# A change to a kernel

A Trainium2 kernel in raw Bass. Each change is traced through the code before it is run; then its result is given, and at the end why.

## The inputs

From the reference program:

~~~python
D_MODEL = 1024
BATCH = 1
SEQ = 512
DEPTH = 2
N_MIXERS = 2
N_GLA_LAYERS = (DEPTH + 1) // 2
N_SWA_LAYERS = DEPTH // 2
GLA_HEADS = 4
GLA_DK = D_MODEL // 2
GLA_DV = D_MODEL
GLA_HK = GLA_DK // GLA_HEADS
GLA_HV = GLA_DV // GLA_HEADS
GLA_GATE_RANK = 16
GLA_GATE_NORMALIZER = 16.0
GLA_CHUNK = 64
GLA_IN = 2 * GLA_DK + 2 * GLA_DV + GLA_GATE_RANK
SWA_HEAD_DIM = 64
SWA_Q_HEADS = D_MODEL // SWA_HEAD_DIM
SWA_GROUP = 8
SWA_KV_HEADS = SWA_Q_HEADS // SWA_GROUP
SWA_WINDOW = 128
SWA_BLOCK = SWA_WINDOW
SWA_IN = (SWA_Q_HEADS + 2 * SWA_KV_HEADS) * SWA_HEAD_DIM
D_FF = 4 * D_MODEL
NORM_EPS = 1e-6
DEPTH_2 = 1
CONV_CH = D_MODEL
CONV_WIDTH = 31
N_HEADS = 16
HEAD_DIM = 64
ATTN_DIM = N_HEADS * HEAD_DIM
DILATION_GROUPS = ((128, 1), (512, 4), (2048, 16))
ATTN_BLOCK = 128
D_FF_2 = 2816
FFN_CONV_WIDTH = 3
EPS = 1e-6
SPLITS = (2 * CONV_CH, 2 * CONV_CH + ATTN_DIM, 2 * CONV_CH + 2 * ATTN_DIM, 2 * CONV_CH + 3 * ATTN_DIM)
_drawn_inputs = setup_inputs
def setup_inputs(seed=0):
    out = dict(first_inputs(seed))
    for name, value in second_inputs(seed + 1).items():
        if name != "x":
            out[name + "_2"] = value
    return out
def setup_inputs(seed=0):
    import zlib
    import numpy as np
    out = dict(_drawn_inputs(seed))
    spreads = {}
    factors = {'gla_b_gate_up': 8.0,
     'swa_sinks': 7.848,
     'gate_b_2': 8.0,
     'conv_b_2': 8.0,
     'conv_norm_g_2': 3.541,
     'q_norm_g_2': 8.0,
     'k_norm_g_2': 8.0,
     'ffn_conv_b_2': 7.807}
    for name, (base, spread) in spreads.items():
        noise = np.random.default_rng([zlib.crc32(name.encode()), seed]).standard_normal(out[name].shape)
        drawn = base * np.exp(spread * noise) if base else spread * noise
        out[name] = __import__('jax').numpy.asarray(drawn.astype(out[name].dtype))
    for name, factor in factors.items():
        out[name] = (out[name] * factor).astype(out[name].dtype)
    return out
~~~

## The kernel

This version passes the check below. Parts that the changes do not touch are left out, as marked.

~~~python
from contextlib import ExitStack
import numpy as np
import concourse.bass as bass
from concourse import mybir
from concourse.alu_op_type import AluOpType as A
F32 = mybir.dt.float32
F32R = mybir.dt.float32r
AF = mybir.ActivationFunctionType
AX = mybir.AxisListType
T = 512
D = 1024
DC = D // 128
# ... lines 13 to 23 left out
    at = 0
# ... lines 25 to 38 left out
        at, n = CONST_AT[name]
# ... lines 40 to 62 left out
        self.ap, self.n, self.wh, self.wl, self.freed = ap, n, wh, wl, freed
class Dry:
    def wait_ge(self, sem, value):
        pass
    def then_inc(self, sem, by):
        pass
# ... lines 69 to 72 left out
class Kit:
    def __init__(self, m, d, units, at, value):
        self.m, self.d, self.units, self.at = m, d, units, at
        self.sems, self.count, self.value = {}, {}, value
        self.free = [None] * 8
        self.cut = {}
    def ring(self, *banks, begin=0):
        self.banks, self.taken = banks, begin
    def bank(self):
        self.taken += 1
        return self.banks[(self.taken - 1) % len(self.banks)]
    def mark(self, name, *key, by=1):
        self.count[name] = self.count.get(name, 0) + by
        self.value[(name,) + key] = self.count[name]
        return self.sems.get(name), by
    def also(self, name, *key):
        self.value[(name,) + key] = self.count[name]
    def on(self, name, *key):
        if not self.sems:
            return None, 1
        return self.sems[name], self.value[(name,) + key]
def plan(m, d):
    units, at, holds = [], {}, [None] * SPLIT
    state = {"taken": 0}
    def add(name, tiles, n=DC, extra=None, freed=None):
        at[name] = len(units)
# ... lines 99 to 132 left out
    ups = [d["up2"][j // 2 + FC2 * (j % 2)] for j in range(2 * FC2)]
# ... lines 134 to 141 left out
def memory(nc):
    m = Memory()
    at = [(nc.sbuf_base + 31) // 32 * 32]
# ... lines 145 to 154 left out
    at[0] = (at[0] + 511) // 512 * 512
    m.X = place("X", [128, 4, D])
    m.HH = place("HH", [128, DC, T], F32R)
    m.HL = place("HL", [128, DC, T], F32R)
# ... lines 159 to 163 left out
    m.MT = over("MT", [128, 4, D], rows)
# ... lines 165 to 171 left out
    gains = at[0]
    m.GAIN = place("GAIN", [128, 2, D])
    at[0] = gains + 8704
# ... lines 175 to 222 left out
    m.psum = nc.alloc_psum_tensor("ps", [128, 4096], F32)
    m.ps = [m.psum[:, i * 512:(i + 1) * 512] for i in range(8)]
    return m
def pair(m, b, n=1024):
    return m.psum[:, b * 512:b * 512 + n]
def tile(t):
    return slice(t * 128, t * 128 + 128)
def col(m, what, t):
    at = {"post": 0, "pre": 4, "post_root": 8, "pre_root": 12}[what] + t
    return m.SMALL[:, at:at + 1]
def eps(m):
    return m.SMALL[:, 54:55]
def cst(m, name):
    at, n = CONST_AT[name]
    return m.CONST[:, at:at + n]
def par(m, name, a=0, n=None):
    at, size = PAR_AT[name]
    return m.PAR[:, at + a:at + a + (size if n is None else n)]
POST_OF = {"mlp0": "post_mix0", "mix1": "post_mlp0", "mlp1": "post_mix1", "in2": "post_mlp1"}
def rows_done(u, n, t):
    return ("rows", u + n - 1, t) if t < 3 else ("unit", u + n - 1)
# ... lines 244 to 264 left out
ATT_KEYS = [(0, 128), (0, 256), (0, 384), (0, 512)]
ATT_PLACE = [0, 128, 384, 768]
ATT_GROUPS = [[0, 1], [2], [3]]
ATT_TURNS = [[(0, 0), (0, 1), (0, 2), (0, 3)], [(1, 1), (1, 2), (1, 3)], [(2, 2), (2, 3), (3, 3)]]
ATT_COLS = [512, 384, 384]
ATT_BANKS = [(1, 4), (2, 5), (3, 6)]
ATT_TURN_BANKS = [(1, 4, 2), (5, 6, 3)]
# ... lines 272 to 277 stand in the diff
    for c in range(c0, x.n if c1 is None else c1):
        wh, wl = x.wh[:, c * 128:(c + 1) * 128], x.wl[:, c * 128:(c + 1) * 128]
        if c == 0:
            e.wait_ge(*k.on("wlo", u))
            if k.free[b]:
                e.wait_ge(*k.on(*k.free[b]))
        for ready in need(c) if need else []:
            e.wait_ge(*k.on(*ready))
        e.matmul(ps, wh, hi[:, c, cols], start=c == 0, stop=False)
        e.matmul(ps, wh, lo[:, c, cols], start=False, stop=False)
        y = e.matmul(ps, wl, hi[:, c, cols], start=False, stop=c == x.n - 1)
        if used and c < x.n - 1:
            y.then_inc(*k.mark(used, c))
        if c == x.n - 1 and h:
            y.then_inc(*k.mark("unit", u))
            k.free[b] = (ev, u)
            k.value["bank", u] = b
def tokens(e, k, u, n, hi, lo, c0, t, b, ev, need=None, begin=True, end=True, halves=(0, 1)):
    m = k.m
    for c in range(n):
        x = k.units[u + c]
        if t == 0:
            e.wait_ge(*k.on("wlo", u + c))
        if begin and c == 0:
            for f in halves:
                if k.free[b + f]:
                    e.wait_ge(*k.on(*k.free[b + f]))
        for ready in need(c0 + c) if need else []:
            e.wait_ge(*k.on(*ready))
        xh, xl = hi[:, c0 + c, tile(t)], lo[:, c0 + c, tile(t)]
        first, last = begin and c == 0, end and c == n - 1
        for f in halves:
            w = slice(f * 512, f * 512 + 512)
            e.matmul(m.ps[b + f], xh, x.wh[:, w], start=first, stop=False)
            e.matmul(m.ps[b + f], xl, x.wh[:, w], start=False, stop=False)
            y = e.matmul(m.ps[b + f], xh, x.wl[:, w], start=False, stop=last)
        if t == 3:
            y.then_inc(*k.mark("unit", u + c))
        elif last:
            y.then_inc(*k.mark("rows", u + c, t))
        if last:
# ... lines 319 to 348 stand in the diff
        between(2)
    part(0, 4, 4)
    if between:
        between(3)
    part(1, 4, 4)
    part(2, 0, 4)
    t_turn(e, k, tag, 0)
    part(2, 4, 4)
    part(3, 0, 2)
    t_turn(e, k, tag, 1)
    part(3, 2, 6)
    t_turn(e, k, tag, 2)
def t_ends_early(e, k, u, hi, lo, tag, ev, need, between):
    def part(t, c, n, b):
        tokens(e, k, u + c, n, hi, lo, c, t, b, (ev, tag, t), need, c == 0, c + n == 8)
# ... lines 364 to 374 left out
    t_turn(e, k, tag, 0)
    part(3, 0, 4, 0)
    t_turn(e, k, tag, 1)
    part(3, 4, 4, 0)
    t_turn(e, k, tag, 2)
def t_four(e, k, u, hi, lo, b, b3, need):
    for c in range(DC):
        for j in range(3):
            product(e, k, u + j, hi, lo, 2, b + j, need, c0=c, c1=c + 1)
    product(e, k, u + 3, hi, lo, 2, b3, need)
def t_gla(e, k):
    m, ps = k.m, k.m.ps
    u = k.at["gla_in"]
    hi, lo = m.HH, m.HL
    ident = cst(m, "ident")
    def decays(h):
# ... lines 391 to 394 left out
        for t in range(4):
            x = e.matmul(ps[b][:, t * 128:(t + 1) * 128], m.LA[:, t, h * 128:(h + 1) * 128], cst(m, "cum"),
                         start=True, stop=True)
        x.then_inc(*k.mark("cum", h))
        k.free[b] = ("dec2", h)
# ... lines 400 to 405 left out
        k.free[6] = ("ke", h)
# ... lines 407 to 415 left out
        k.free[b] = ("ev", u + j)
# ... lines 417 to 432 left out
    def intra(t):
# ... lines 434 to 437 left out
        for h in range(4):
            side, col = slice(64 * (h % 2), 64 * (h % 2) + 64), h // 2 * 256
# ... lines 440 to 447 left out
    def inter(n):
        b = GLA_O[n % 2]
        e.wait_ge(*k.on("st", n - 1, 3))
        for h in range(4):
            side, col = slice(64 * (h % 2), 64 * (h % 2) + 64), h // 2 * 256
# ... lines 453 to 455 left out
        k.free[b] = ("o", n)
# ... lines 457 to 467 left out
        k.free[2] = ("og", t, 1)
        k.free[3] = ("og", t, 3) if t > 1 else ("oraw", t)
# ... lines 470 to 498 left out
    for p in range(8):
        q, t = p // 4, p % 4
        tokens(e, k, v + 4 * q, 4, hi, lo, 4 * q, t, 2 * (p % 2), (("va", "v")[q], q, t))
# ... lines 502 to 506 left out
    k.ring(0, 1)
    for j in range(7):
        product(e, k, g + j, hi, lo, 2, k.bank(), ev="ae")
        if j == 0:
            scores()
        elif j % 2:
# ... lines 513 to 520 left out
    b = k.bank()
    product(e, k, g + 7, hi, lo, 2, b, ev="ae", c1=5, used="gused")
# ... lines 523 to 526 left out
    product(e, k, g + 7, hi, lo, 2, b, ev="ae", c0=5)
    inter(7)
    t_ends(e, k, k.at["gla_out"], hi, lo, 0, "mlp0", "sc", lambda t: lambda c: [("hlo", "o", t, c // 4)], turn_o,
           (0, 4, 2, 0))
def t_mlp(e, k, layer):
    m, at = k.m, k.at
    tag, then = ("mlp0", "mix1") if layer == 0 else ("mlp1", "in2")
    def ups(u, n):
        for j in range(n):
            product(e, k, u + j, m.HH, m.HL, 2, k.bank())
    def downs(o):
        for q in range(2):
            u = at[f"down{layer}{o}"] + 4 * q
            for t in range(4):
# ... lines 541 to 549 stand in the diff
        k.ring(*range(6))
        if part:
            ups(at[f"up{layer}{part}"], 8)
    t_ends(e, k, at[f"down{layer}3"], m.HIDH, m.HIDL, 8, then, "mv", lambda t: lambda c: [("hid", layer, 16 + c)])
def t_swa(e, k):
    m, ps = k.m, k.m.ps
    u = k.at["swa_in"]
    def set_v():
        e.wait_ge(*k.on("ae", u + 1))
        e.wait_ge(*k.on(*k.free[7]))
        for t in range(4):
            x = e.transpose(ps[7][:, t * 128:(t + 1) * 128], m.WQ[:, 7, t * 128:(t + 1) * 128], cst(m, "ident"))
        x.then_inc(*k.mark("wvt"))
        k.free[7] = ("wv",)
    def score(p):
        e.wait_ge(*k.on("ae", u + 2 + p))
        e.wait_ge(*k.on("ae", u))
        for g, group in enumerate(SWA_GROUPS):
# ... lines 568 to 580 left out
    def turn(i):
        for g in range(2):
# ... lines 583 to 585 left out
            for j, blk in SWA_TURNS[g]:
                c = SWA_PLACE[blk] + j * 128 - SWA_KEYS[blk][0]
                x = e.transpose(ps[b][:, f:f + 128], m.PW[:, i % 4, c:c + 128], cst(m, "ident"))
# ... lines 589 to 591 left out
    def out(p):
        e.wait_ge(*k.on("wv"))
        e.wait_ge(*k.on(*k.free[7]))
        for j, f in ((0, 0), (2, 256), (1, 512), (3, 768)):
            n = min(256, 512 - 128 * j)
            for s in range(2):
                i, half = 2 * p + s, slice(64 * s, 64 * s + 64)
                e.wait_ge(*k.on("ptv" if s and j % 2 else "pta", "w", i, j % 2))
                x = e.matmul(ps[7][half, 128 * j:128 * j + n], m.WV[:, j, half], m.PTW[:, s, f:f + n], start=j == 0,
                             stop=j == 3, skip_group_check=True)
# ... lines 602 to 608 stand in the diff
        tokens(e, k, w + c, n, m.WOH, m.WOL, c, 0, 0, None, lambda c: [("wol", c)], c == 0, False, (f,))
    for p in range(8):
        if p:
            score(p)
        if p >= 2:
            out(p - 2)
        if p < 6:
            product(e, k, u + 4 + p, m.HH, m.HL, 2, 0, ev="ae", c1=4)
# ... lines 617 to 620 left out
            product(e, k, u + 4 + p, m.HH, m.HL, 2, 0, ev="ae", c0=4)
# ... lines 622 to 635 left out
    def between(n):
        if n == 0:
            out(6)
        elif n < 3:
# ... lines 640 to 642 left out
    t_ends_early(e, k, k.at["swa_out"], m.WOH, m.WOL, "mlp1", "mv", lambda c: [("wol", c)], between)
def t_second(e, k):
    m, ps, at = k.m, k.m.ps, k.at
    ident = cst(m, "ident")
    def norm_qk(c):
        for j, b in ((0, 3), (1, 6)):
            e.wait_ge(*k.on("qksq", c, j))
            e.wait_ge(*k.on(*k.free[b]))
            e.matmul(ps[b][:, :], cst(m, "blk"), m.AT2[:, j, :], start=True, stop=True).then_inc(*k.mark("blk", c, j))
            k.free[b] = ("qkln", c, j)
    def turn_v(c):
        e.wait_ge(*k.on("ev", at["qkv"] + 3 * c + 2))
        e.wait_ge(*k.on(*k.free[3]))
        for t in range(4):
            x = e.transpose(ps[3][:, t * 128:(t + 1) * 128], m.TMP[:, 0, t * 128:(t + 1) * 128], ident)
        x.then_inc(*k.mark("v2t", c))
        k.free[3] = ("v2", c)
# ... lines 660 to 675 left out
    def turn(i, g):
# ... lines 677 to 679 left out
        for j, blk in ATT_TURNS[g]:
            c = ATT_PLACE[blk] + j * 128
            x = e.transpose(ps[b][:, f:f + 128], m.P[:, i % 2, c:c + 128], ident)
            f += 128
        x.then_inc(*k.mark("turn", "a", i, g))
        k.free[b] = ("pt", "a", i, g)
# ... lines 686 to 701 left out
        k.free[7] = ("o2", p)
    def conv_norm(h):
# ... lines 704 to 707 left out
        for t in range(2):
            f = HALF[h].start + t * 128
            x = e.matmul(ps[b][:, t:t + 1], m.ACC[:, f:f + 128], cst(m, "ones")[:, 0:1], start=True, stop=True)
        x.then_inc(*k.mark("sums", h))
        k.free[b] = ("root", "conv", h)
    def spread(h):
        e.wait_ge(*k.on("dg", h))
        e.wait_ge(*k.on(*k.free[3]))
# ... lines 716 to 724 stand in the diff
        product(e, k, at["qkv"] + j, m.HH, m.HL, 2, k.bank(), ev="ev" if j == 2 else "ae")
    norm_qk(0)
    for c in range(1, 9):
        u = at["qkv"] + 3 * c
        hi, lo = m.HH, m.HL
        product(e, k, u, hi, lo, 2, 0, ev="ae", c1=2)
# ... lines 731 to 733 left out
        product(e, k, u, hi, lo, 2, 0, ev="ae", c0=2)
# ... lines 735 to 737 left out
        product(e, k, u + 1, hi, lo, 2, 0, ev="ae")
        product(e, k, u + 2, hi, lo, 2, 2, ev="ev" if c < 8 else "ae")
# ... lines 740 to 742 left out
    product(e, k, u, m.HH, m.HL, 2, 0, ev="ae")
    turns(7)
    product(e, k, u + 1, m.HH, m.HL, 2, 1, ev="ae")
    out(7)
    k.ring(0, 1, 2, begin=2)
    u = at["gate"]
    for j in range(5, 16):
        product(e, k, u + j, m.HH, m.HL, 2, k.bank(), ev="ae", used="used" if j == 15 else None)
    k.ring(0, 1, 2)
    u = at["attn_out"]
    t_four(e, k, u, m.HH, m.HL, 1, 4, lambda c: [("hlo", "attn", c)])
    conv_norm(0)
    conv_norm(1)
    for j in range(4, 8):
        product(e, k, u + j, m.HH, m.HL, 2, k.bank())
# ... lines 758 to 762 left out
    k.ring(0, 1, 2)
    for j in range(4, 8):
        product(e, k, u + j, m.OH, m.OL, 2, k.bank())
    t_ends(e, k, at["out2"], m.HH, m.HL, 0, "ffn", "x", lambda t: lambda c: [("hlo", "y", c)])
def t_ffn(e, k):
    m, at = k.m, k.at
    def ups(u, a, b):
        for j in range(a, b):
            product(e, k, u + j, m.HH, m.HL, 2, k.bank())
    def downs(o):
        for q in range(2):
            n = 2 if o == 2 and q else 4
            u = at[f"fdown{o}"] + 4 * q
# ... lines 776 to 784 stand in the diff
    ups(at["fup_b"], 0, 12)
    k.ring(0, 1, 2)
    downs(1)
    downs(2)
def tensor_program(e, k):
    t_gla(e, k)
    t_mlp(e, k, 0)
# ... lines 792 to 795 left out
def a_cut(e, k, upto):
    m = k.m
    u = k.cut.get("hi", 0)
    while u <= min(upto, len(k.units) - 1):
# ... lines 800 to 802 left out
        if x.freed:
            e.wait_ge(*k.on(*x.freed))
        e.activation(x.wh[:, 0:n], m.WR[:, u % RAW, 0:n], AF.Copy).then_inc(*k.mark("whi", u))
        u += 1
    k.cut["hi"] = u
def a_mean(e, k, where, tag, t, src, ready):
    m = k.m
    e.wait_ge(*k.on(*ready))
    e.activation(m.HL[:, :, tile(t)], src.rearrange("p (c a) -> p c a", c=8), AF.Square,
                 accum_out=col(m, where, t)).then_inc(*k.mark("ss", tag, t))
    e.wait_ge(*k.on("ss", tag, t))
# ... lines 814 to 823 stand in the diff
    def after(t):
        if post == "post_mix0":
            a_mean(e, k, "post", post, t, pair(m, k.value.get(("bank", u + 7, t), 0)), rows_done(u, 8, t))
        elif post:
            a_mean(e, k, "post", post, t, m.MT[:, t, :], ("mv", tag, t))
    def ahead(t):
        a_mean(e, k, "pre", tag, t, m.X[:, t, :], ("x", tag, t))
    a_cut(e, k, u + 7)
    if early:
# ... lines 833 to 845 left out
        ahead(1)
        after(2)
        a_cut(e, k, following)
        a_split(e, k, tag, 1)
        ahead(2)
    a_cut(e, k, following + 3)
# ... lines 852 to 857 stand in the diff
    u = k.at["gla_in"]
    v, g = k.at["gla_v"], k.at["gla_g"]
    DEC = m.SMALL[:, 16:48].rearrange("p (h n) -> p h n", h=4)
    bc, e2, e1, e3 = m.BC[:, 0, :], m.BC[:, 1, :], m.ACC[:, :], m.DG[:, :]
    mean = (m.ACC, m.RS2)
    bcv = bc.rearrange("p (n c) -> p n c", n=8)
    def log_gates():
# ... lines 865 to 867 left out
        for t in range(4):
            e.wait_ge(*k.on("la0", t))
            e.activation(m.LA[:, t, :], m.LA[:, t, :], AF.Exp, scale=-1.0).then_inc(*k.mark("la1", t))
# ... lines 871 to 873 left out
    def decays(h):
# ... lines 875 to 878 left out
        else:
            e.wait_ge(*k.on("y", "mix0", 3))
        e.activation(bc, ps[b][:, :], AF.Copy).then_inc(*k.mark("dec0", h))
        e.wait_ge(*k.on("ev", u + 5 + h))
        e.activation(e1, ps[b][:, :], AF.Exp).then_inc(*k.mark("dec1", h))
        e.activation(e2, ps[b][:, :], AF.Exp, scale=-1.0).then_inc(*k.mark("dec2", h))
# ... lines 885 to 890 left out
    def turn_k(h):
        e.wait_ge(*k.on("ket", h))
        e.activation(m.KET[:, h, :, :], ps[6][:, :].rearrange("p (t a) -> p t a", t=4), AF.Copy).then_inc(*k.mark("ke", h))
    def evac_v(t):
        b = k.value.get(("bank", v + 3, t), 0)
        e.wait_ge(*k.on(*rows_done(v, 4, t)))
        e.activation(m.V[:, t, :], pair(m, b), AF.Copy).then_inc(*k.mark("va", 0, t))
    def evac_g(j):
        e.wait_ge(*k.on("unit", g + j))
        e.activation(m.G[:, j, :], psum(k, g + j), AF.Silu).then_inc(*k.mark("ae", g + j))
# ... lines 901 to 906 left out
    def o_root(i):
        e.wait_ge(*k.on("osum", 4 * i + 3))
        e.activation(m.GROOT[:, 8 * i:8 * i + 8], m.GSUM[:, 8 * i:8 * i + 8], AF.Sqrt, bias=eps(m), scale=1.0 / 256).then_inc(
            *k.mark("oroot", i))
    def o_cut(t, q):
        e.wait_ge(*k.on("og", t, 3 if q else 1))
        e.wait_ge(*(k.on("unit", g + 7) if q else k.on("gused", 3)))
        e.activation(m.HH[:, 4 * q:4 * q + 4, tile(t)], m.G[:, 4 * q:4 * q + 4, tile(t)], AF.Copy).then_inc(
# ... lines 915 to 967 left out
def a_mlp(e, k, layer):
    m, at = k.m, k.at
    post, then = ("post_mlp0", "mix1") if layer == 0 else ("post_mlp1", "in2")
    def hidden(u, i):
# ... lines 972 to 977 left out
        e.activation(m.HIDH[:, i % 16, :], buf, AF.Copy).then_inc(*k.mark("hidh", u))
    def ups(u, i, a, n):
        for j in range(a, n):
            a_cut(e, k, u + j + 3)
            if j:
                hidden(u + j - 1, i + j - 1)
        a_cut(e, k, u + n + 3)
        hidden(u + n - 1, i + n - 1)
# ... lines 986 to 996 left out
def a_swa(e, k):
    m, ps = k.m, k.m.ps
# ... lines 999 to 1001 left out
    e.activation(bq8, par(m, "swa_bq"), AF.Copy, scale=0.125).then_inc(*k.mark("b8", 0))
    e.activation(m.SMALL[:, 55:56], par(m, "qn"), AF.Copy, scale=0.125).then_inc(*k.mark("b8", 1))
    def evac(j):
        p = psum(k, u + j)
        e.wait_ge(*k.on("unit", u + j))
        if j == 0:
            e.activation(m.WK[:, :], p, AF.Identity, bias=par(m, "swa_bk")).then_inc(*k.mark("ae", u + j))
        elif j == 1:
            e.activation(m.WQ[:, 7, :], p, AF.Identity, bias=par(m, "swa_bv")).then_inc(*k.mark("ae", u + j))
        else:
# ... lines 1012 to 1014 left out
            e.activation(m.WQ[:, j - 2, :], p, AF.Identity, bias=bq8[:, j - 2:j - 1], scale=0.125).then_inc(
                *k.mark("ae", u + j))
    def set_v():
        e.wait_ge(*k.on("wvt"))
        e.activation(m.WV[:, :, :], ps[7][:, :].rearrange("p (t f) -> p t f", t=4), AF.Copy).then_inc(*k.mark("wv"))
    def turn(i, g):
# ... lines 1021 to 1024 left out
        e.activation(m.PTW[:, i % 2, a:b], ps[(3, 6)[g]][:, 0:b - a], AF.Copy).then_inc(*k.mark("pta", "w", i, g))
# ... lines 1026 to 1035 left out
    def high(c):
        e.wait_ge(*k.on("pv", "w", 2 * c + 1))
        e.activation(m.WOH[:, c, :], ps[7][:, :], AF.Copy).then_inc(*k.mark("woh", c))
# ... lines 1039 to 1067 left out
def a_second(e, k):
    m, ps, at = k.m, k.m.ps, k.at
# ... lines 1070 to 1089 left out
    def evac_glu(j):
        if j % 2 == 0:
# ... lines 1092 to 1095 left out
            e.activation(m.AT2[:, c % 2, :], psum(k, at["glu"] + j), AF.Sigmoid).then_inc(*k.mark("ae", at["glu"] + j))
        else:
            taps.add(j // 2)
    def evac_qk(c, j):
# ... lines 1100 to 1104 left out
        e.activation(dst, psum(k, u), AF.Copy).then_inc(*k.mark("ae", u))
    def square_qk(c, j):
        dst = (m.Q2, m.K2)[j][:, c % 2, :]
        e.wait_ge(*k.on("ae", at["qkv"] + 3 * c + j))
# ... lines 1109 to 1113 left out
    def turn_v(c):
# ... lines 1115 to 1117 left out
        e.activation(m.V2[:, c % 3, :, :], ps[3][:, :].rearrange("p (t f) -> p t f", t=4), AF.Copy).then_inc(
            *k.mark("v2", c))
    def turn(i, g):
# ... lines 1121 to 1124 left out
        e.activation(m.PT[3 * (i % 2) + g], ps[ATT_TURN_BANKS[i % 2][g]][:, 0:n], AF.Copy).then_inc(*k.mark("pt", "a", i, g))
# ... lines 1126 to 1136 left out
    def norm_qk(c):
# ... lines 1138 to 1141 left out
        for j in range(2):
            e.wait_ge(*k.on("qkln", c, j))
            e.activation(m.AT2[:, j, :], m.AT2[:, j, :], AF.Exp, scale=-0.5).then_inc(*k.mark("qkex", c, j))
    def end(p):
        e.wait_ge(*k.on("pv", "a", 2 * p + 1))
        e.activation(m.O[:, p, :], ps[7][:, :], AF.Copy).then_inc(*k.mark("o2", p))
# ... lines 1148 to 1155 left out
    def conv_root(i):
        e.wait_ge(*k.on("sums", i))
        e.activation(m.SMALL[:, 48 + 2 * i:50 + 2 * i], ps[3][:, 0:2], AF.Sqrt, bias=eps(m), scale=1.0 / D).then_inc(
            *k.mark("root", "conv", i))
    def conv_spread(i):
        e.wait_ge(*k.on("spread", i))
        e.activation(m.RS2[:, HALF[i]], ps[3][:, HALF[i]], AF.Copy).then_inc(*k.mark("rs", i))
# ... lines 1163 to 1217 left out
    for c in range(8):
# ... lines 1219 to 1223 left out
        e.activation(m.HH[:, c, :], m.O[:, c, :], AF.Copy).then_inc(*k.mark("hhi", "attn", c))
        if c == 6:
            evac_gate(15)
    def conv_out(c):
# ... lines 1228 to 1232 left out
        e.activation(m.OH[:, c, :], tmp, AF.Copy).then_inc(*k.mark("oh", c))
# ... lines 1234 to 1248 left out
    def evac_y(j):
        e.wait_ge(*k.on("y", j))
        e.wait_ge(*k.on("unit", at["attn_out"] + 7))
        e.activation(m.HH[:, j, :], m.TMP[:, j % 2, :], AF.Copy).then_inc(*k.mark("hhi", "y", j))
# ... lines 1253 to 1261 left out
def a_ffn(e, k):
    m, at = k.m, k.at
    def evac_up(j):
# ... lines 1265 to 1268 left out
        e.wait_ge(*k.on("pads", "ffn"))
# ... lines 1270 to 1275 left out
    def later(j):
        if j > 2 and j % 2:
# ... lines 1278 to 1281 left out
            e.activation(m.HIDH[:, i % 16, :], m.TMP[:, i % 2, :], AF.Copy).then_inc(*k.mark("fhidh", i))
# ... lines 1283 to 1306 left out
def f_unit(k, j):
    return k.at["fup_a"] + j if j < 32 else k.at["fup_b"] + j - 32
def psum(k, u):
    return k.m.ps[k.value.get(("bank", u), 0)]
# ... lines 1311 to 1318 left out
def v_cut(e, k, upto):
    m = k.m
    u = k.cut.get("lo", 0)
# ... lines 1322 to 1333 left out
    k.cut["lo"] = u
def v_inverse(e, k, where, tag, t):
    r = col(k.m, where + "_root", t)
    e.wait_ge(*k.on("root", tag, t))
    e.reciprocal(r, r).then_inc(*k.mark("inv", tag, t))
def v_normed(e, k, tag, t):
    m = k.m
    v_inverse(e, k, "pre", tag, t)
    e.wait_ge(*k.on("inv", tag, t))
    e.wait_ge(*k.on("gains", tag))
# ... lines 1344 to 1354 stand in the diff
    p, out = pair(m, k.value.get(("bank", u + n - 1, t), 0)), m.MT[:, t, :]
    e.wait_ge(*k.on(*rows_done(u, n, t)))
    if first:
        e.tensor_copy(out, p).then_inc(*k.mark("mv", *key))
    else:
        e.tensor_tensor(out, p, out, A.add).then_inc(*k.mark("mv", *key))
def v_ends(e, k, u, following, post, tag, early=False):
    m = k.m
    def head(t):
        x = m.X[:, t, :]
        if post is None:
            e.wait_ge(*k.on(*rows_done(u, 8, t)))
            e.tensor_tensor(x, pair(m, k.value.get(("bank", u + 7, t), 0)), x, A.add).then_inc(*k.mark("x", tag, t))
        elif post != "post_mix0":
# ... lines 1369 to 1371 left out
    def middle(t):
        if post:
            x, y = m.X[:, t, :], m.MT[:, t, :]
            v_inverse(e, k, "post", post, t)
            e.wait_ge(*k.on("inv", post, t))
            e.wait_ge(*k.on("gains", tag))
            p = pair(m, k.value.get(("bank", u + 7, t), 0)) if post == "post_mix0" else y
            e.scalar_tensor_tensor(y, p, col(m, "post_root", t), m.GAIN[:, 0, :], A.mult, A.mult).then_inc(
                *k.mark("sc", tag, t))
            e.wait_ge(*k.on("sc", tag, t))
            e.tensor_tensor(x, x, y, A.add).then_inc(*k.mark("x", tag, t))
    v_cut(e, k, u + 7)
    if early:
        head(0)
        middle(0)
        head(1)
        v_normed(e, k, tag, 0)
        middle(1)
        head(2)
        v_normed(e, k, tag, 1)
        v_split(e, k, tag, 0)
        middle(2)
        v_cut(e, k, following)
        v_normed(e, k, tag, 2)
        v_split(e, k, tag, 1)
        v_cut(e, k, following + 1)
    else:
        for t in range(3):
            head(t)
            middle(t)
            if t:
# ... lines 1403 to 1414 stand in the diff
    u = k.at["gla_in"]
    bc, e2, e1, e3 = m.BC[:, 0, :], m.BC[:, 1, :], m.ACC[:, :], m.DG[:, :]
    bcv, e3v = bc.rearrange("p (n c) -> p n c", n=8), e3.rearrange("p (n c) -> p n c", n=8)
    v, g, mean = k.at["gla_v"], k.at["gla_g"], (m.ACC, m.RS2)
    DEC = m.SMALL[:, 16:48].rearrange("p (h n) -> p h n", h=4)
    mask = cst(m, "glam").rearrange("p (h c) -> p h c", h=1).broadcast_to((128, 8, 64))
    def evac(j):
# ... lines 1422 to 1424 left out
            e.tensor_copy(m.KI[:, j, :], p).then_inc(*k.mark("ev", u + j))
        elif j == 4:
            e.wait_ge(*k.on("const"))
            e.tensor_scalar(m.GLR[:, :], p[0:64, :], cst(m, "ident")[0:64, 16:17], None, A.add).then_inc(*k.mark("ev", u + j))
        else:
            e.tensor_scalar(m.Q[:, j - 5, :], p, 128.0 ** -0.5, None, A.mult).then_inc(*k.mark("ev", u + j))
# ... lines 1431 to 1435 left out
    def decays(h):
        e.wait_ge(*k.on("dec1", h))
        e.wait_ge(*k.on("ev", u + 5 + h))
        e.tensor_tensor(m.Q[:, h, :], m.Q[:, h, :], e1, A.mult).then_inc(*k.mark("qd", "q", h))
# ... lines 1440 to 1446 left out
        e.tensor_tensor(e3, e3, m.KI[:, h, :], A.mult).then_inc(*k.mark("kend", h))
        e.wait_ge(*k.on("kend", h))
        e.tensor_tensor(m.KI[:, h, :], m.KI[:, h, :], e2, A.mult).then_inc(*k.mark("qd", "k", h))
    def evac_v(t):
        b, out = k.value.get(("bank", v + 7, t), 0), m.V[:, t, :]
        e.wait_ge(*k.on(*rows_done(v + 4, 4, t)))
        e.wait_ge(*k.on("va", 0, t))
        e.tensor_tensor(out, pair(m, b), out, A.add).then_inc(*k.mark("v", 1, t))
    def masks(i):
# ... lines 1456 to 1458 left out
        e.tensor_tensor(m.ATT[:, 2 * i:2 * i + 2, :, :].rearrange("p t h c -> p (t h) c"),
                        ps[2 + i].rearrange("p (h c) -> p h c", h=8), mask, A.mult).then_inc(*k.mark("mask", i))
    def chunk(n):
        if n == 7:
            return
        for pair in range(2):
            b = GLA_DS[n % 2][pair]
            for f in range(2):
                h = 2 * pair + f
                e.wait_ge(*k.on("ds", n, pair))
                if n == 0:
                    e.tensor_copy(m.ST[:, h, :], ps[b][:, f * 256:(f + 1) * 256]).then_inc(*k.mark("st", n, h))
                else:
                    e.wait_ge(*k.on("inter", n))
                    e.wait_ge(*k.on("dec", 3))
                    e.scalar_tensor_tensor(m.ST[:, h, :], m.ST[:, h, :], DEC[:, h, n:n + 1],
                                           ps[b][:, f * 256:(f + 1) * 256], A.mult, A.add).then_inc(*k.mark("st", n, h))
    def outs(n):
        e.wait_ge(*(k.on("inter", n) if n else k.on("intra", 0)))
        e.wait_ge(*k.on("y", "mix0", 3))
        e.tensor_copy(m.M[:, n, :], ps[GLA_O[n % 2]][:, :]).then_inc(*k.mark("o", n))
    def o_norm(i):
# ... lines 1481 to 1483 left out
        for n in range(4 * i, 4 * i + 4):
            for p in range(2):
# ... lines 1486 to 1488 left out
                e.tensor_scalar(o, o, m.GROOT[:, 2 * n + p:2 * n + p + 1], None, A.mult).then_inc(*k.mark("on", n))
    def gated(t, p, f):
        turned = ps[2 + p][:, f * 256:f * 256 + 256].rearrange("q (s c) -> q s c", s=2)
        gates = m.G[:, 4 * p:4 * p + 4, tile(t)].rearrange("q (s f) c -> q f s c", f=2)[:, f]
        return turned, gates
    def o_gate(t, last=True):
        for j, (p, f) in enumerate(((0, 0), (0, 1), (1, 0), (1, 1))):
# ... lines 1496 to 1498 left out
            if j < 3 or last:
                e.wait_ge(*k.on("ae", g + (7 if last else 4 * p + 2 + f)))
                e.scalar_tensor_tensor(dst, src, par(m, "gla_g_norm", f, 1), dst, A.mult, A.mult).then_inc(
                    *k.mark("og", t, j))
            else:
                e.wait_ge(*k.on("ket", 3))
                e.tensor_scalar(half(t), src, par(m, "gla_g_norm", f, 1), None, A.mult).then_inc(*k.mark("oraw", t))
    def half(t):
        return m.DG[:, t * 256:t * 256 + 256].rearrange("q (s c) -> q s c", s=2)
    def o_late(t):
        dst = gated(t, 1, 1)[1]
        e.wait_ge(*k.on("oraw", t))
        e.wait_ge(*k.on("ae", g + 7))
        e.tensor_tensor(dst, half(t), dst, A.mult).then_inc(*k.mark("og", t, 3))
    def o_cut(t, q):
        c = slice(4 * q, 4 * q + 4)
        e.wait_ge(*k.on("hhi", "o", t, q))
        e.tensor_tensor(m.HL[:, c, tile(t)], m.G[:, c, tile(t)], m.HH[:, c, tile(t)].bitcast(F32), A.subtract).then_inc(
# ... lines 1517 to 1576 left out
def v_mlp(e, k, layer):
    m, at = k.m, k.at
    post, then = ("post_mlp0", "mix1") if layer == 0 else ("post_mlp1", "in2")
# ... lines 1580 to 1584 left out
        e.tensor_scalar(buf, psum(k, u), 0.0, None, A.max).then_inc(*k.mark("ev", u))
# ... lines 1586 to 1588 left out
    def ups(u, i, a, n):
        for j in range(a, n):
            v_cut(e, k, u + j + 3)
            if j:
                hidden(u + j - 1, i + j - 1)
        v_cut(e, k, u + n + 3)
        hidden(u + n - 1, i + n - 1)
# ... lines 1596 to 1610 left out
def v_swa(e, k):
    m, ps = k.m, k.m.ps
    u = k.at["swa_in"]
    def score(i):
# ... lines 1615 to 1629 left out
        e.tensor_scalar(st[:, 4:8], st[:, 0:4], par(m, "sinks", 8 * (i % 2) + i // 2, 1), -1.0, A.max, A.mult).then_inc(
            *k.mark("nmax", "w", i))
    def weigh(i):
# ... lines 1633 to 1637 left out
        for blk in range(4):
            p = m.PW[:, i % 4, SWA_PLACE[blk]:SWA_PLACE[blk] + SWA_KEYS[blk][1]]
            e.wait_ge(*k.on("den", "w", i))
            e.tensor_scalar(p, p, st[:, 16 + blk:17 + blk], None, A.mult).then_inc(*k.mark("pn", "w", i))
# ... lines 1642 to 1666 left out
def v_second(e, k):
    m, ps, at = k.m, k.m.ps, k.at
    taps = Taps()
    def more(n):
        for what, c, t in taps.take(n):
            if what == "tap" and t:
# ... lines 1673 to 1677 left out
                e.scalar_tensor_tensor(m.M[:, c, :], m.AP[:, c, t:t + T], par(m, "conv_w", c * 31 + t, 1), m.M[:, c, :],
                                       A.mult, A.add).then_inc(*k.mark("tap", c, t))
    def evac_glu(j):
        c = j // 2
        if j % 2:
            e.wait_ge(*k.on("unit", at["glu"] + j))
            e.wait_ge(*k.on("ae", at["glu"] + j - 1))
            e.tensor_tensor(m.AP[:, c, 30:30 + T], psum(k, at["glu"] + j), m.AT2[:, c % 2, :], A.mult).then_inc(
                *k.mark("ev", at["glu"] + j))
            taps.add(c)
    def norm_qk(c):
        for j in range(2):
# ... lines 1690 to 1692 left out
            e.scalar_tensor_tensor(dst, dst, g, m.AT2[:, j, :], A.mult, A.mult).then_inc(*k.mark("qk", c, j))
# ... lines 1694 to 1698 left out
        e.tensor_copy(m.TMP[:, 0, :], psum(k, u)).then_inc(*k.mark("ev", u))
# ... lines 1700 to 1711 left out
    def negate(i):
        st = m.STAT[:, i % 4, :]
        e.wait_ge(*k.on("smax", "a", i, 2))
        e.tensor_scalar(st[:, 4:8], st[:, 0:4], -1.0, None, A.mult).then_inc(*k.mark("nmax", "a", i))
    def weigh(i):
# ... lines 1717 to 1719 left out
        for blk in range(4):
            p = m.P[:, i % 2, ATT_PLACE[blk]:ATT_PLACE[blk] + ATT_KEYS[blk][1]]
            e.wait_ge(*k.on("den", "a", i))
            e.tensor_scalar(p, p, st[:, 16 + blk:17 + blk], None, A.mult).then_inc(*k.mark("pna", "a", i))
    def conv_inverse(i):
        r = m.SMALL[:, 48 + 2 * i:50 + 2 * i]
        e.wait_ge(*k.on("root", "conv", i))
        e.reciprocal(r, r).then_inc(*k.mark("inv", "conv", i))
        for j in range(2):
            f = HALF[i].start + j * 128
            e.wait_ge(*k.on("inv", "conv", i))
            e.tensor_scalar(m.DG[:, f:f + 128], cst(m, "ident"), r[:, j:j + 1], None, A.mult).then_inc(*k.mark("dg", i))
# ... lines 1732 to 1775 left out
    for c in range(8):
        e.wait_ge(*k.on("hhi", "attn", c))
        e.tensor_tensor(m.HL[:, c, :], m.O[:, c, :], m.HH[:, c, :].bitcast(F32), A.subtract).then_inc(
            *k.mark("hlo", "attn", c))
    def evac_b(j):
        u = at["attn_out"] + j
        e.wait_ge(*k.on("unit", u))
        e.wait_ge(*k.on("ae", at["gate"] + 8 + j))
        e.tensor_tensor(m.GB[:, j, :], psum(k, u), m.GB[:, j, :], A.mult).then_inc(*k.mark("ev", u))
    def conv_out(c):
        if c < 8:
# ... lines 1787 to 1790 left out
            e.scalar_tensor_tensor(tmp, m.M[:, c, :], par(m, "conv_norm", c, 1), m.RS2[:, :], A.mult, A.mult).then_inc(
# ... lines 1792 to 1812 left out
    def evac_y(j):
        u, tmp = u0 + j, m.TMP[:, j % 2, :]
        e.wait_ge(*k.on("unit", u))
        e.wait_ge(*(k.on("hlo", "y", j - 2) if j > 1 else k.on("ol", 6 + j)))
        e.tensor_tensor(tmp, psum(k, u), m.GA[:, j, :], A.mult).then_inc(*k.mark("ev", u))
# ... lines 1818 to 1822 left out
        e.tensor_tensor(m.HL[:, j, :], tmp, m.HH[:, j, :].bitcast(F32), A.subtract).then_inc(*k.mark("hlo", "y", j))
# ... lines 1824 to 1829 left out
def v_ffn(e, k):
    m, at = k.m, k.at
    def later(j):
# ... lines 1833 to 1837 left out
        if j > 2 and j % 2:
# ... lines 1839 to 1841 left out
            e.tensor_tensor(tmp, tmp, m.VAL[:, i % 2, :], A.mult).then_inc(*k.mark("ug", i))
        if 1 <= j <= 2 * FC2:
            i, g = (j - 1) // 2, (j - 1) % 2
            tmp = m.TMP[:, i % 2, :] if g else m.VAL[:, i % 2, :]
            for t in (1, 0):
# ... lines 1847 to 1850 left out
                e.scalar_tensor_tensor(tmp, m.UP[:, 2 * (i % 2) + g, t:t + T], par(m, "fcw", (i + FC2 * g) * 3 + t, 1), tmp,
                                       A.mult, A.add).then_inc(*k.mark("uc", j - 1, t))
# ... lines 1853 to 1858 left out
        e.tensor_copy(m.UP[:, 2 * (i % 2) + g, 2:2 + T], psum(k, u)).then_inc(*k.mark("ev", u))
        later(j)
        v_cut(e, k, u + 4)
    def downs(o):
        for q in range(2):
            n = 2 if o == 2 and q else 4
            u = at[f"fdown{o}"] + 4 * q
            for t in range(4):
# ... lines 1867 to 1869 left out
                e.wait_ge(*k.on(*rows_done(u, n, t)))
                e.tensor_tensor(x, p, x, A.add).then_inc(*k.mark("xo", u, t))
    e.memset(m.UP[:, :, 0:2], 0.0).then_inc(*k.mark("pads", "ffn"))
# ... lines 1873 to 1890 left out
    m, at = k.m, k.at
# ... lines 1892 to 1916 left out
def sync_program(e, k):
    m, d, at = k.m, k.d, k.at
    def gains(tag, i, ready):
        e.wait_ge(*k.on(*ready))
        e.dma_start(m.GAIN[:, :, :], d["gain"][i]).then_inc(*k.mark("gains", tag, by=16))
    e.dma_start(m.X[:, 0, :], d["x"][0]).then_inc(*k.mark("x_in0", by=16))
    e.dma_start(m.GAIN[:, 1, :], d["gain"][0, :, 1, :]).then_inc(*k.mark("gains", "mix0", by=16))
    e.dma_start(m.CONST[:, 0:N_EARLY], d["const"][:, 0:N_EARLY]).then_inc(*k.mark("const", by=16))
    e.dma_start(m.X[:, 1, :], d["x"][1]).then_inc(*k.mark("x_in1", by=16))
    fetch(e, k, 0)
    e.dma_start(m.X[:, 2, :], d["x"][2]).then_inc(*k.mark("x_in2", by=16))
    fetch(e, k, 2)
    e.dma_start(m.X[:, 3, :], d["x"][3]).then_inc(*k.mark("x_in3", by=16))
# ... lines 1930 to 1939 left out
    e.wait_ge(*k.on("turned", "mix1", 3, 1))
    e.dma_start(m.MT[:, :, :], d["bias"]).then_inc(*k.mark("bias", by=16))
# ... lines 1942 to 1954 left out
    e.dma_start(m.GAIN[:, 1, :], d["gain"][5, :, 1, :]).then_inc(*k.mark("gains", "ffn", by=16))
    fetch(e, k, len(k.units))
    for t in range(4):
        e.wait_ge(*k.on("xo", at["fdown2"] + 4, t))
        e.dma_start(d["out"][t], m.X[:, t, :]).then_inc(*k.mark("out", t, by=16))
    e.wait_ge(*k.on("out", 3))
PROGRAMS = (sync_program, tensor_program, scalar_program, vector_program, gpsimd_program)
def program(nc, d):
    m = memory(nc)
    units, at = plan(m, d)
    value = {}
    for _ in range(2):
        count = {}
        for engine in PROGRAMS:
# ... lines 1969 to 2037 left out
        at, n = PAR_AT[name]
# ... lines 2039 to 2067 left out
~~~

## The check

Each version is built for the chip and then run in the instruction-level simulator with its race detector on. The run must end, and the outputs must be finite and agree with the reference within bounds. A version can fail by a data race, a semaphore race, a deadlock, NaN or inf, wrong values, a read of memory that it has not written, or a refusal by the build. The simulator fills memory that was never written with NaN and refuses most reads of bytes that still belong to an earlier tile.

## Change 1, to the kernel above

~~~diff
--- before.py
+++ after.py
@@ -272,6 +272,8 @@
 GATES = [0, 2, 6, 1, 3, 4, 5] + list(range(7, 16))
 GLA_O = (6, 7)
 GLA_DS = ((2, 3), (4, 5))
+def turn_bank(tag, t):
+    return 0 if tag != "mix0" and t == 3 else 6
 def product(e, k, u, hi, lo, h, b, need=None, ev="ev", c0=0, c1=None, used=None):
     m, x, cols = k.m, k.units[u], COLS[h]
     ps = m.ps[b][:, cols]
@@ -319,30 +321,39 @@
             k.free[b] = k.free[b + 1] = ev
             k.value["bank", u + c, t] = b
 def t_turn(e, k, tag, t):
-    m = k.m
+    m, b = k.m, turn_bank(tag, t)
     e.wait_ge(*k.on("y", tag, t))
     e.wait_ge(*k.on("const"))
     for g in range(2):
-        if k.free[6 + g]:
-            e.wait_ge(*k.on(*k.free[6 + g]))
+        if g and tag != "mix0" and t == 3:
+            e.wait_ge(*k.on("yb", tag))
+        if k.free[b + g]:
+            e.wait_ge(*k.on(*k.free[b + g]))
         for c in range(4):
             f = (4 * g + c) * 128
-            x = e.transpose(m.ps[6 + g][:, c * 128:(c + 1) * 128], m.MT[:, t, f:f + 128], cst(m, "ident"))
+            x = e.transpose(m.ps[b + g][:, c * 128:(c + 1) * 128], m.MT[:, t, f:f + 128], cst(m, "ident"))
         x.then_inc(*k.mark("turned", tag, t, g))
-        k.free[6 + g] = ("hlo", tag, t, g)
+        k.free[b + g] = ("hlo", tag, t, g)
 def t_starts(e, k, u, tag, evs):
     m = k.m
-    for j in range(4):
-        product(e, k, u + j, m.HH, m.HL, 0, 2 + j, lambda c: [("hlo", tag, 1, c // 4)])
-        if tag == "mix0" and j in (1, 3):
-            t_turn(e, k, tag, 2 + j // 2)
-        if tag != "mix0" and j == 2:
-            t_turn(e, k, tag, 3)
-    for j in range(4):
-        product(e, k, u + j, m.HH, m.HL, 1, 2 + j, lambda c: [("hlo", tag, 3, c // 4)], evs[j])
+    early = lambda c: [("hlo", tag, 1, c // 4)]
+    if tag == "mix0":
+        for j in range(4):
+            product(e, k, u + j, m.HH, m.HL, 0, 2 + j, early)
+            if j % 2:
+                t_turn(e, k, tag, 2 + j // 2)
+    else:
+        product(e, k, u, m.HH, m.HL, 0, 2, early)
+        product(e, k, u + 1, m.HH, m.HL, 0, 3, early)
+        product(e, k, u + 2, m.HH, m.HL, 0, 4, early, c1=5)
+        t_turn(e, k, tag, 3)
+        product(e, k, u + 2, m.HH, m.HL, 0, 4, early, c0=5)
+    for j, ev in enumerate(evs):
+        product(e, k, u + j, m.HH, m.HL, 1, 2 + j, lambda c: [("hlo", tag, 2, c // 4), ("hlo", tag, 3, c // 4)], ev)
 def t_ends(e, k, u, hi, lo, c0, tag, ev, need=None, between=None, banks=(0, 2, 4, 0)):
     def part(t, c, n):
-        tokens(e, k, u + c, n, hi, lo, c0 + c, t, banks[t], (ev, tag, t), need and need(t), c == 0, c + n == 8)
+        freed = ("x" if ev == "sc" and t == 3 else ev, tag, t)
+        tokens(e, k, u + c, n, hi, lo, c0 + c, t, banks[t], freed, need and need(t), c == 0, c + n == 8)
     part(0, 0, 4)
     part(1, 0, 4)
     if between:
@@ -541,9 +552,9 @@
                 tokens(e, k, u, 4, m.HIDH, m.HIDL, 8 * (o % 2) + 4 * q, t, 2 * k.bank(), ("mv", u, t),
                        lambda c: [("hid", layer, 8 * o + c % 8)])
     u = at[f"up{layer}a"]
-    t_starts(e, k, u, tag, ["ev"] * 4)
-    k.ring(*range(6))
-    ups(u + 4, 12)
+    t_starts(e, k, u, tag, ["ev"] * 3)
+    k.ring(*range(6), begin=5)
+    ups(u + 3, 13)
     for o, part in ((0, "b"), (1, "c"), (2, None)):
         k.ring(0, 1, 2, begin=min(o, 1))
         downs(o)
@@ -602,7 +613,8 @@
                 if j == 3:
                     x.then_inc(*k.mark("pv", "w", i))
         k.free[7] = ("wol", p)
-    t_starts(e, k, u, "mix1", ["ae"] * 4)
+    t_starts(e, k, u, "mix1", ["ae"] * 3)
+    product(e, k, u + 3, m.HH, m.HL, 2, 5, ev="ae")
     set_v()
     def ahead(c, n, f):
         w = k.at["swa_out"]
@@ -716,9 +728,9 @@
         e.matmul(ps[3][:, HALF[h]], cst(m, "ones"), m.DG[:, HALF[h]], start=True, stop=True).then_inc(*k.mark("spread", h))
         k.free[3] = ("rs", h)
     u = at["glu"]
-    t_starts(e, k, u, "in2", ["ae", "ev"] * 2)
-    k.ring(*range(6))
-    for j in range(4, 16):
+    t_starts(e, k, u, "in2", ["ae", "ev", "ae"])
+    k.ring(*range(6), begin=5)
+    for j in range(3, 16):
         product(e, k, u + j, m.HH, m.HL, 2, k.bank(), ev="ev" if j % 2 else "ae")
     k.ring(0, 1, 2)
     for j in range(3):
@@ -776,9 +788,9 @@
             for t in range(4):
                 tokens(e, k, u, n, m.HIDH, m.HIDL, 8 * (o % 2) + 4 * q, t, 2 * k.bank(), ("xo", u, t),
                        lambda c: [("hid", "f", 8 * o + c % 8)])
-    t_starts(e, k, at["fup_a"], "ffn", ["ev"] * 4)
-    k.ring(*range(6))
-    ups(at["fup_a"], 4, 32)
+    t_starts(e, k, at["fup_a"], "ffn", ["ev"] * 3)
+    k.ring(*range(6), begin=5)
+    ups(at["fup_a"], 3, 32)
     k.ring(0, 1, 2)
     downs(0)
     k.ring(*range(6))
@@ -814,10 +826,10 @@
     e.activation(col(m, where + "_root", t), col(m, where, t), AF.Sqrt, bias=eps(m), scale=1.0 / D).then_inc(
         *k.mark("root", tag, t))
 def a_split(e, k, tag, t):
-    m = k.m
+    m, b = k.m, turn_bank(tag, t)
     for g in range(2):
         e.wait_ge(*k.on("turned", tag, t, g))
-        e.activation(m.HH[:, 4 * g:4 * g + 4, tile(t)], m.ps[6 + g].rearrange("p (c a) -> p c a", c=4),
+        e.activation(m.HH[:, 4 * g:4 * g + 4, tile(t)], m.ps[b + g].rearrange("p (c a) -> p c a", c=4),
                      AF.Copy).then_inc(*k.mark("hhi", tag, t, g))
 def a_ends(e, k, u, following, post, tag, early=False):
     m = k.m
@@ -852,6 +864,10 @@
     a_split(e, k, tag, 2)
     after(3)
     ahead(3)
+    e.wait_ge(*k.on("xg", tag))
+    e.wait_ge(*k.on("inv", tag, 3))
+    e.activation(m.MT[:, 3, 512:1024], m.MT[:, 1, 512:1024], AF.Copy, scale=col(m, "pre_root", 3)).then_inc(
+        *k.mark("yb", tag))
     a_split(e, k, tag, 3)
 def a_gla(e, k):
     m, ps = k.m, k.m.ps
@@ -1344,11 +1360,11 @@
     e.scalar_tensor_tensor(m.MT[:, t, :], m.X[:, t, :], col(m, "pre_root", t), m.GAIN[:, 1, :], A.mult, A.mult).then_inc(
         *k.mark("y", tag, t))
 def v_split(e, k, tag, t):
-    m = k.m
+    m, b = k.m, turn_bank(tag, t)
     for g in range(2):
         hh = m.HH[:, 4 * g:4 * g + 4, tile(t)]
         e.wait_ge(*k.on("hhi", tag, t, g))
-        e.tensor_tensor(m.HL[:, 4 * g:4 * g + 4, tile(t)], m.ps[6 + g].rearrange("p (c a) -> p c a", c=4),
+        e.tensor_tensor(m.HL[:, 4 * g:4 * g + 4, tile(t)], m.ps[b + g].rearrange("p (c a) -> p c a", c=4),
                         hh.bitcast(F32), A.subtract).then_inc(*k.mark("hlo", tag, t, g))
 def v_rows(e, k, u, n, t, key, first=False):
     m = k.m
@@ -1403,12 +1419,34 @@
                 v_split(e, k, tag, t - 1)
             v_normed(e, k, tag, t)
         v_cut(e, k, following + 2)
+    def last():
+        x, y, xg = m.X[:, 3, :], m.MT[:, 0, :], m.MT[:, 1, :]
+        e.wait_ge(*k.on("gains", tag))
+        if post:
+            e.wait_ge(*k.on("turned", tag, 0, 1))
+            if post == "post_mix0":
+                e.wait_ge(*k.on(*rows_done(u, 8, 3)))
+                p = pair(m, k.value.get(("bank", u + 7, 3), 0))
+            else:
+                e.wait_ge(*k.on("mv", tag, 3))
+                p = m.MT[:, 3, :]
+            e.tensor_tensor(y, p, m.GAIN[:, 0, :], A.mult).then_inc(*k.mark("yg", tag))
+            v_inverse(e, k, "post", post, 3)
+            e.wait_ge(*k.on("inv", post, 3))
+            e.wait_ge(*k.on("yg", tag))
+            e.scalar_tensor_tensor(x, y, col(m, "post_root", 3), x, A.mult, A.add).then_inc(*k.mark("x", tag, 3))
+        e.wait_ge(*k.on("x", tag, 3))
+        e.wait_ge(*k.on("turned", tag, 1, 1))
+        e.tensor_tensor(xg, x, m.GAIN[:, 1, :], A.mult).then_inc(*k.mark("xg", tag))
+        v_split(e, k, tag, 2)
+        v_inverse(e, k, "pre", tag, 3)
+        e.wait_ge(*k.on("inv", tag, 3))
+        e.wait_ge(*k.on("xg", tag))
+        e.tensor_scalar(m.MT[:, 3, 0:512], xg[:, 0:512], col(m, "pre_root", 3), None, A.mult).then_inc(*k.mark("y", tag, 3))
     head(3)
     v_cut(e, k, following + 2)
-    v_split(e, k, tag, 2)
-    middle(3)
+    last()
     v_cut(e, k, following + 3)
-    v_normed(e, k, tag, 3)
     v_split(e, k, tag, 3)
 def v_gla(e, k):
     m, ps = k.m, k.m.ps
~~~

### Trace

1. The hunks in diff order.
- `turn_bank` is new: 0 for t=3 outside "mix0", else 6.
- `t_turn` uses banks b and b+1; g=1 of t=3 outside "mix0" waits on "yb".
- `t_starts` starts three units (banks 2, 3, 4) and splits unit 2 around `t_turn(3)`. Its second half waits for hlo 2 and hlo 3.
- `t_ends` makes the bank release of t=3 "x" where ev is "sc".
- `t_mlp`, `t_swa`, `t_second` and `t_ffn` run unit 3 whole, in bank 5.
- `a_split` and `v_split` follow `turn_bank`.
- `a_ends` has ACT write MT[3, 512:1024] from MT[1] and mark "yb".
- `v_ends` replaces `middle(3)` and `v_normed(3)` by `last()`, with MT[0] and MT[1] as scratch and the names "yg" and "xg".

2. Can the bank-0/1 transposes overwrite a live output? `t_ends` has banks (0, 2, 4, 0), so part 3 fills banks 0 and 1, and `tokens` sets both free entries to the freed key.
- For mix1 and in2 the key is ("mv", tag, 3), marked by the VectorE copy out of PSUM.
- For ffn it is ("x", "ffn", 3), marked by the add in `head(3)`.
- For mlp0 it is ("x", "mlp0", 3). That x waits `inv post 3`, which needs ACT's root and its Square of the pair, and it also waits "yg". Both readers are therefore finished.

The next user of banks 0 and 1 waits ("hlo", tag, 3, g). Closed.

3. Does the bank ring still match? `k.ring(*range(6), begin=5)` gives `self.banks[5 % 6]` = 5 for unit 3, then 0, 1, 2 for units 4, 5, 6. In `t_second`, j=3 is odd and gets "ev", and `["ae", "ev", "ae"]` covers 0 to 2. In SWA, unit 3 goes to bank 5 with "ae". There bank 5's earlier release comes from part 2 and is waited on in `product` at c=0.

4. Is unit 2's split accumulation sound? The first call runs c=0..4 with start at c=0, the second runs c=5..7 with stop at c=7, both in bank 4. The transposes between them write banks 0 and 1, so their `first_mm` clearing touches other banks. The second-half products start only after the first-half group in that bank has stopped. Neither first-half call marks "unit", because h is 0.

5. Are the weights there before the turn? PE needs wlo for following to following+2. VectorE runs `v_cut(following + 2)` before `last()`, and following+3 comes after it, when unit 3 is needed. This matches the new order.

6. Is there a wait cycle at the tail?
- VectorE: yg, x, xg, `v_split(2)`, pre inverse, y, `v_cut`, `v_split(3)`.
- ACT: `a_split(2)`, `after(3)`, `ahead(3)`, yb, `a_split(3)`.
- PE: turn 2, two first halves and c=0..4 of the third, turn 3, c=5..7 of the third.

`v_split(2)` needs hhi 2, which ACT marks before `after(3)`. `ahead(3)` needs x, which precedes xg. yb needs xg and `inv tag 3`, and neither waits on turn 3. Turn 2 waits hlo 1 in banks 6 and 7, already issued in both the early and the other branch. No cycle appears.

7. Are the scratch rows of MT free? yg writes MT[0] after `turned 0,1`, and xg writes MT[1] after `turned 1,1`. y writes MT[3, 0:512] after `inv tag 3`, behind x, which is behind the post Square and yg, the last readers of MT[3]. yb writes the other 512 columns under the same inverse. PE reads the low half after "y" and the high half after "yb". The bias DMA waits `turned mix1 3,1`, which follows yb and y, so MT[1] has been read. Closed.

8. Is each operand legal and the arithmetic the same? yg takes one PSUM input at most, and the ACT scale is a [128, 1] column. The result is (p·gain0)·root + x, then (x·gain1)·root, which equals the old product up to rounding. GAIN's last reader is now xg, before y. The load lines that release GAIN are left out.

9. Which engines touch banks 0 and 1 for tag mlp0, t=3? ACT's `after(3)` runs `a_mean(... pair(m, ...), rows_done(u, 8, t))`, a Square over the PSUM pair. VectorE's `last()` has:
`e.wait_ge(*k.on(*rows_done(u, 8, 3)))`
`p = pair(m, k.value.get(("bank", u + 7, 3), 0))`
`e.tensor_tensor(y, p, m.GAIN[:, 0, :], A.mult)`.
`rows_done(u, 8, 3)` is ("unit", u+7) for both, so one PE increment releases both. Both cover psum[:, 0:1024], banks 0 and 1, on all 128 partitions.

10. Does another wait order this pair? Before yg, VectorE waits gains, `turned 0,1` and rows; none is "ss", "root" or `inv post 3`. `v_inverse(e, k, "post", post, 3)` comes after yg. ACT's Square waits only the unit, and "yg" appears in no ACT wait. The removed `middle(3)` waited `inv post` before reading p, which ordered its read after ACT's Square. For t=0..2 `middle` still does so. The order is lost only for t=3.

11. Do two reads matter? The Trainium skill's PSUM page says two different engines on one bank and quadrant at once collide, ScalarE-read with VectorE-read included, and colliding readers mostly get wrong data. At mix1, mlp1 and in2 yg reads MT in SBUF, and ffn has no yg, so only mlp0 is exposed.

12. Weighing: the deadlock, space, stale-read and value suspicions close. The remaining fault is the unordered ACT and VectorE access to banks 0 and 1 at mlp0. It is unordered on every schedule, and both are released by the same increment. It counts as a PSUM bank conflict; what stays uncertain is whether the detector counts a read against a read. The forecast is a data race.

Verdict before the run: it fails with a data race (chance of passing: 36 in 100).

### Result

The version failed with a data race.

~~~text
PsumBankConflict: PSUM bank conflict (core 0): Activation READ(ps) and the earlier DVE READ(ps) both use PSUM bank 0, partitions 0-31, and nothing orders them: the earlier instruction is DVE instruction #188 and engine Activation is only synchronized with DVE instructions through #184.
Prior Instruction I-15786 : DVE TensorTensor wait:S[s_unit]>=33 out=[dt.float32@MT_59_set:[[4096, 128], [1, 1024]]] in=[dt.float32@ps_set:[[4096, 128], [1, 1024]], dt.float32@GAIN_64_set:[[2048, 128], [1, 1024]]] op=AluOpType.mult  update:S[s_yg]++1
Current Instruction I-12796 : ACT Activation wait:S[s_unit]>=33 out=[dt.float32r@HL_54_set+384:[[4096, 128], [512, 8], [1, 128]], dt.float32@SMALL_51_set+3:[[144, 128], [1, 1]]] in=[dt.float32@ps_set:[[4096, 128], [1, 1024]], 0, 1, 0] func=ActivationFunctionType.Square  update:S[s_ss]++1
~~~

## Trying a fix

Steps 9 and 10 already found this fault: DVE #188 is the `yg` multiply for mlp0, ACT I-12796 is `after(3)`'s Square, and both wait `s_unit` at 33. ACT's knowledge of DVE ends at #184. A repair must order the `yg` read after ACT's `ss` increment.

~~~diff
--- before.py
+++ after.py
@@ -1427,4 +1427,5 @@
             if post == "post_mix0":
                 e.wait_ge(*k.on(*rows_done(u, 8, 3)))
+                e.wait_ge(*k.on("ss", post, 3))
                 p = pair(m, k.value.get(("bank", u + 7, 3), 0))
             else:
~~~

The Square has left banks 0 and 1 before `yg` reads them. VectorE already waited `root` of the same row right after `yg`, so no new cycle arises. Each ACT Square is followed by ACT's own wait on `ss`, so later increments follow the counted ones. The first run stopped at mlp0, so a fault in the reused MT rows or in the left-out gain loads may still be hidden; the trace of those looks sound. Chance of passing: 77 in 100.

The patched version passed the check.

The pass confirms that the wait on `("ss", post, 3)` clears the conflict and that no second fault shows in the simulator; the patched version was not run on a chip. The patch cures the fault. It gives up the overlap of the mlp0 multiply with ACT's Square, and keeps the multiply ahead of the wait for the root. A wait on `yg` in ACT before its Square would order the two reads as well, so the try was too strict in saying that the `yg` read must come after the `ss` increment.

## Why change 1 failed

The rule is the one that step 11 takes from the Trainium skill's PSUM page: two engines may not access one PSUM bank and quadrant at once, reads included.

Before the change `middle(3)` kept it: it waited `inv post 3` before it touched `p`, and the inverse needs the root, which needs ACT's "ss".

A chip would be harmed too if the reads overlap (not run): the page reports `PSUM_COLLISION` and mostly wrong data for colliding readers.

The trace in hindsight. The forecast of the trace was right. Steps 9 and 10 decided it and hold: one shared unit wait, and `inv post 3` taken only after yg. Step 11 rightly limited the exposure to mlp0, the one tag whose yg reads PSUM.

Step 2's "VectorE copy out of PSUM" rested on left-out lines of `head`; `v_rows` also has an add form, which would release the banks equally. Steps 5 and 6 partly rested on left-out lines of the cut and end functions. Step 1 is too broad on `t_starts`: for "mix0" it still runs the first halves of four units and splits none. Step 7 is too broad in calling the post Square and yg the last readers of MT[3]: at mlp0 both read PSUM, and ffn has neither.

The result settles step 12's doubt whether the detector counts a read against a read: it does. The pass of the patched version shows that the remaining rearrangement, with turn 3 in banks 0 and 1 and the split unit, builds and runs in the simulator, with the early multiply kept.

To carry over. When a change moves a PSUM read ahead of a wait on a statistic another engine computes from the same bank, check whether that wait was the only thing keeping the two engines' reads apart.
